# A change to a kernel

A Trainium2 kernel in raw Bass. Each change is traced through the code before it is run; then its result is given, and at the end why.

## The inputs

From the reference program:

~~~python
D_MODEL = 1024
BATCH = 1
SEQ = 256
DEPTH = 2
MEM_LEN = 256
D_FF = 2816
FFN_RES = 0.5
EPS = 1e-6
MIX_W = D_MODEL
CONV_W = D_MODEL // 4
CONV_LEN = 3
HG_HEAD_DIM = 64
HG_W = 3 * D_MODEL // 8
HG_HEADS = HG_W // HG_HEAD_DIM
HG_EXP_CLIP = 80.0
RW_HEAD_DIM = 64
RW_W = MIX_W - CONV_W - HG_W
RW_HEADS = RW_W // RW_HEAD_DIM
RW_DECAY_RANK = 64
RW_A_RANK = 64
RW_G_RANK = 128
RW_PROJ = 3 * RW_W + RW_DECAY_RANK + RW_A_RANK + RW_G_RANK
RW_SPLITS = (RW_W, 2 * RW_W, 3 * RW_W, 3 * RW_W + RW_DECAY_RANK, 3 * RW_W + RW_DECAY_RANK + RW_A_RANK)
RW_DECAY_SCALE = 0.606531
RW_GN_EPS = 64e-5
CONV_PROJ = 3 * CONV_W
HG_PROJ = 4 * HG_W
IN_W = CONV_PROJ + HG_PROJ + RW_PROJ
CHUNK = 64
XA_HEADS = 4
XA_HEAD_DIM = D_MODEL // XA_HEADS
GRID_W = 64
CTX_LEN = 256
HEAD_DIM = 128
FNET_GROUPS = 4
FNET_GROUP_DIM = 64
FNET_WIDTH = FNET_GROUPS * FNET_GROUP_DIM
GQA_Q_HEADS = 6
GQA_KV_HEADS = 2
GQA_GROUP = GQA_Q_HEADS // GQA_KV_HEADS
ROPE_THETA = 10000.0
Q_BLOCK = 128
def setup_inputs(seed=0):
    out = dict(first_inputs(seed))
    for name, value in second_inputs(seed + 1).items():
        if name != "x":
            out[name + "_2"] = value
    return out
def setup_inputs(seed=0):
    import zlib
    import numpy as np
    out = dict(_drawn_inputs(seed))
    spreads = {}
    factors = {'ffn1_norm': 2.772,
     'conv_b': 3.194,
     'hgrn_lb_logits': 6.384,
     'hgrn_norm': 4.091,
     'rwkv_k_k': 5.999,
     'rwkv_ln_w': 4.628,
     'rwkv_ln_b': 4.461,
     'xattn_norm': 8.0,
     'mem_norm': 7.251,
     'ffn2_norm': 4.092,
     'ctx_2': 3.701,
     'b_mod_2': 2.718,
     'ab_q_norm_2': 8.0,
     'ab_k_norm_2': 8.0,
     'na_rpb_2': 8.0}
    for name, (base, spread) in spreads.items():
        noise = np.random.default_rng([zlib.crc32(name.encode()), seed]).standard_normal(out[name].shape)
        drawn = base * np.exp(spread * noise) if base else spread * noise
        out[name] = jnp.asarray(drawn.astype(out[name].dtype))
    for name, factor in factors.items():
        out[name] = (out[name] * factor).astype(out[name].dtype)
    return out
~~~

## The kernel

This version passes the check below. Parts that the changes do not touch are left out, as marked.

~~~python
from contextlib import ExitStack
import numpy as np
import concourse.bass as bass
from concourse import mybir
F32 = mybir.dt.float32
U32 = mybir.dt.uint32
F32R = mybir.dt.float32r
ALU = mybir.AluOpType
ACT = mybir.ActivationFunctionType
AX = mybir.AxisListType
CH = 32
NSLOT = 3
NHI = 2
D = 1024
KT = 8
# ... lines 16 to 23 left out
class Queue:
    def __init__(self, name, chain):
        self.name, self.chain, self.ops, self.n, self.sem = name, chain, [], 0, None
    def __call__(self, fn, *after, inc=True, chain=None):
        waits = flat(after)
        if (self.chain if chain is None else chain) and self.n:
            waits.append((self, self.n))
        if inc:
            self.n += 1
        self.ops.append([waits, fn, inc])
        return (self, self.n) if inc else None
    def mark(self):
        if not self.ops[-1][2]:
            self.ops[-1][2] = True
            self.n += 1
        return (self, self.n)
    def raw(self, fn, *after):
        self.ops.append([flat(after) + ([(self, self.n)] if self.chain and self.n else []), fn, False])
    def dma(self, dst, src, arrival, *after):
        self.raw(lambda e: e.dma_start(dst, src).then_inc(arrival.sem, 16), *after)
        arrival.n += 1
        return (arrival, 16 * arrival.n)
    def play(self, eng):
        seen = {}
        for waits, fn, inc in self.ops:
            for q, v in waits:
                if seen.get(q.sem, 0) < v:
# ... lines 51 to 64 left out
class Arrival:
    def __init__(self, sem):
        self.sem, self.n = sem, 0
class Banks:
    def __init__(self, banks):
        self.banks, self.i, self.left = banks, 0, {}
# ... lines 71 to 74 left out
    def leave(self, b, *tok):
        self.left[id(b)] = flat(tok)
class Stream:
    def __init__(self, ring, ring_r, hiring_r, sems, pe, dve, idle):
        self.ring, self.ring_r, self.hiring_r, self.pe, self.dve, self.idle = ring, ring_r, hiring_r, pe, dve, idle
        self.arrivals = [Arrival(s) for s in sems]
# ... lines 81 to 92 stand in the diff
        if c in self.ahead:
            at = self.ahead.pop(c)[1]
            for op in self.dve.ops[at - 2:at]:
                op[0], op[1] = [w for w in op[0] if w[0] is self.dve], self.idle
    def blocks(self, key, r0, c0, n=1):
        at = len(self.specs)
        assert at % CH + n <= CH
        for j in range(n):
            self.specs.append((key, r0, c0 + 128 * j))
        c = at // CH
        if at % CH == 0:
            if c:
                self.released[c - 1] = self.pe.mark()
            if self.plain:
                self.cancel(c)
                self.after = self.arrived(c)
            else:
                if c not in self.ahead:
                    self.split(c)
                self.after = self.ahead[c][0]
                self.split(c + 1)
        a, b = 128 * (at % CH), 128 * (at % CH + n)
        if self.plain:
            return self.ring[:, CH * 128 * (c % NSLOT) + a:CH * 128 * (c % NSLOT) + b], [self.after]
        lo = self.ring_r[:, CH * 128 * (c % NSLOT) + a:CH * 128 * (c % NSLOT) + b]
        hi = self.hiring_r[:, CH * 128 * (c % NHI) + a:CH * 128 * (c % NHI) + b]
        return (hi, lo), [self.after]
    def pause(self, ready, fn):
        self.align(CH)
# ... lines 122 to 132 stand in the diff
    def mode(self, plain):
        self.align(CH)
        self.plain = plain
def plan_params():
    out, n = {}, 0
    for l in range(2):
        for name, w in (("ffn1_norm", 8), ("mix_norm", 8), ("xattn_norm", 8), ("mem_norm", 8), ("ffn2_norm", 8),
                        ("conv_w", 6), ("conv_b", 2), ("lbl", 3), ("hgrn_norm", 3), ("mu", 11), ("w0", 3), ("a0", 3),
                        ("k_k", 3), ("k_a", 3), ("r_k", 3), ("ln_w", 3), ("ln_b", 3), ("ln1_g", 8), ("ln1_b", 8),
# ... lines 142 to 156 left out
def make_consts():
# ... lines 158 to 187 left out
    lev = []
    for q in range(7):
        h = 1 << q
        same = (i[:, None] // (2 * h)) == (i[None, :] // (2 * h))
# ... lines 192 to 202 left out
    col = np.arange(64)
# ... lines 204 to 208 left out
def build(nc, x_t, mem_t, ctx_t, params, consts, na_bias, wexp, xd, yd, out, stop):
    es = ExitStack()
    with es:
# ... lines 212 to 218 left out
        ring, ring_r = sb_both("ring", (NSLOT + NHI) * CH * 128)
        PT_ = sb("params_sb", NP)
        CT_ = sb("consts_sb", NC)
        small = sb("small", 512)
# ... lines 223 to 233 left out
        NA = 51828 - (NSLOT + NHI) * CH * 128 - NP - NC - 512
        arena_at = -(-nc.sbuf_base // 32) * 32
        arena, arena_r = sb_both("arena", NA)
# ... lines 237 to 239 left out
        psb = [es.enter_context(nc.psum_tensor(f"ps{i}", [128, 512], F32)) for i in range(8)]
        PE = Queue("pe", False)
        DVE = Queue("dve", True)
        ACTQ = Queue("act", True)
        POOL = Queue("pool", True)
        for q in (PE, DVE, ACTQ, POOL):
            q.sem = es.enter_context(nc.semaphore(f"s_{q.name}"))
        W = Stream(ring[:, 0:NSLOT * CH * 128], ring_r[:, 0:NSLOT * CH * 128],
                   ring_r[:, NSLOT * CH * 128:(NSLOT + NHI) * CH * 128],
                   [es.enter_context(nc.semaphore(f"s_w{i}")) for i in range(NSLOT)], PE, DVE,
# ... lines 250 to 256 left out
        A_rows = Arrival(es.enter_context(nc.semaphore("s_rows")))
        A_g = [Arrival(es.enter_context(nc.semaphore(f"s_gather{i}"))) for i in range(2)]
        A_out = Arrival(es.enter_context(nc.semaphore("s_out")))
        got_par, got_con, got_x, got_mem = [(a, 16) for a in (A_par, A_con, A_x, A_mem)]
# ... lines 261 to 273 stand in the diff
            o = pplan[name if l is None else (name, l)][0]
            return PT_[:, o + j:o + j + n]
        def con(name, j=0, n=None):
            o, w = cplan[name]
            return CT_[:, o + j:o + j + (w if n is None else n)]
        ident = con("ident")
        def barrier():
            toks = [(q, q.n) for q in (DVE, ACTQ, POOL) if q.n]
            if PE.ops:
                toks.append(PE.mark())
            return toks
        def ew(q, fn, *after, **kw):
            return q(fn, *after, **kw)
        def mm(ps, lhsT, rhs, start, stop, *after, inc=False):
            return PE(lambda e: e.matmul(ps, lhsT=lhsT, rhs=rhs, start=start, stop=stop, skip_group_check=True), *after, inc=inc)
# ... lines 289 to 295 left out
        class Halves:
            def __init__(self, lo, hi):
                self.lo, self.hi, self.tok = lo, hi, {}
            def make(self, k, *after, q=None):
                src, lo, hi = self.lo(k), as_r(self.lo(k)), as_r(self.hi(k))
                t = DVE(lambda e: e.tensor_copy(hi, src), *after)
                self.tok[k] = tt(q or DVE, lo, src, hi.bitcast(F32), ALU.subtract, t)
                return self.tok[k]
            def at(self, k, a=0, b=None):
                s_ = slice(a, b)
                return as_r(self.hi(k))[:, s_], as_r(self.lo(k))[:, s_]
        def tr(ps, src, *after, inc=False, n=128):
            return PE(lambda e: e.transpose(ps, src, ident[0:n, 0:n]), *after, inc=inc)
        def tt(q, out_, a, b, op, *after, **kw):
            return q(lambda e: e.tensor_tensor(out_, a, b, op), *after, **kw)
        def ts(q, out_, a, s1, s2, o0, o1, *after, **kw):
            if s2 is None:
                return q(lambda e: e.tensor_scalar(out_, a, s1, None, o0), *after, **kw)
            return q(lambda e: e.tensor_scalar(out_, a, s1, s2, o0, o1), *after, **kw)
        def stt(out_, a, s, b, o0, o1, *after, **kw):
            return DVE(lambda e: e.scalar_tensor_tensor(out_, a, s, b, o0, o1), *after, **kw)
        def v3(ap, w):
            return ap.rearrange("p (k w) -> p k w", w=w)
        def act(out_, a, f, *after, bias=0.0, scale=1.0, acc=None, **kw):
            if acc is not None:
                return ACTQ(lambda e: e.activation(out_, a, f, bias=bias, scale=scale, accum_out=acc), *after, **kw)
            return ACTQ(lambda e: e.activation(out_, a, f, bias=bias, scale=scale), *after, **kw)
        def cp(q, out_, a, *after, **kw):
            if q is ACTQ:
                return q(lambda e: e.copy(out_, a), *after, **kw)
            return q(lambda e: e.tensor_copy(out_, a), *after, **kw)
        B = Banks(psb)
# ... lines 328 to 340 left out
        def power(ap, p, *after):
            t = after
            if p < 0:
                t = DVE(lambda e: e.reciprocal(ap, ap), *after)
            return act(ap, ap, ACT.Sqrt, t)
# ... lines 346 to 348 left out
        def rmsnorm(src, dst, gain, tmp, rs, ready, n=256, halves=None):
# ... lines 350 to 361 left out
        X = lambda k: Xr.v(256 * k, 256)
        U = lambda k: Ur.v(256 * k, 256)
# ... lines 364 to 368 left out
        class Normed:
            def __init__(self, name, l):
                self.gain = lambda k: par(name, l, k)
                self.h = Halves(U, lambda k: Ur.v(2048 + 256 * k, 256))
                self.rs = mrow[:, 0:256]
                self.sq_tok = {}
            def add(self, k, *ready):
                hi, lo = as_r(self.h.hi(k)), as_r(U(k))
# ... lines 377 to 386 left out
            def scale(self, out_, ps, *after):
                return tt(DVE, out_, ps, self.rs, ALU.mult, self.rs_tok, *after)
        def ffn(l, which, pre, nxt):
# ... lines 390 to 392 left out
            S = Reg(8192 + 2 * FT * 256, 2048)
# ... lines 394 to 423 left out
        MB, MF = psb[7], psb[6]
        def modulation(l, f):
            cs = small[:, 400:416]
            t = act(cs, par("c", None, 0, 16), ACT.Silu, f, got_par)
            yield
            left = DVE(lambda e: e.memset(MB[:, :], 0.0), f)
            for n in range(12):
                for k in range(KT):
                    W.align(4)
                    wb, a = W.blocks(("w_mod", l), 128 * k, 512 * n, 4)
                    j = 32 * (k % 4)
                    tm = mm(MB[j:j + 2, :], cs[:, 2 * k:2 * k + 2], wb, k < 4, k >= 4, left, a, t, inc=k == KT - 1)
                    if k == 3:
                        yield
                tr_ = cp(ACTQ, mrow[:, :], MB[:, :], tm, left)
                yield
                yield
                for m in range(4):
                    tm = mm(MF[:, 2 * m:2 * m + 2], mrow[:, 128 * m:128 * m + 128], con("sel"), True, True, tr_, left,
                            inc=m == 3)
                yield
                bm = par("b_mod", l, 4 * n, 4).rearrange("p (m o) -> p m o", o=1).broadcast_to([128, 4, 2])
                md = modv[:, 96 * l + 8 * n:96 * l + 8 * n + 8]
                left = tt(DVE, md.rearrange("p (m o) -> p m o", o=2), MF[:, 0:8].rearrange("p (m o) -> p m o", o=2),
                          bm, ALU.add, tm)
                if n // 2 in (1, 4):
                    left = ts(DVE, md, md, 1.0, None, ALU.add, None)
                yield
        class Filler:
            gen, due = None, 0.0
            def start(self, gen):
                self.gen = gen
                B.banks = psb[0:6]
                B.i = 0
            def step(self, n=1):
                self.due += n
                while self.due >= 1:
                    self.due -= 1
                    if self.gen is not None and next(self.gen, "end") == "end":
                        self.gen = None
# ... lines 464 to 466 left out
        FILL = Filler()
        def mixer(l, pre, nxt):
            uh = pre.h
            Pr = Reg(8192, 29 * 256)
            P = lambda j, n=1: Pr.v(256 * j, 256 * n)
            Yr = Reg(8192 + 7424, 2048)
            Y = lambda j, n=1: Yr.v(256 * j, 256 * n)
            wk = 8192 + 7424 + 2048
            def evac(m, ps, t):
                return pre.scale(P(m), ps[:, 0:256], t)
            pt = linear(("w_mix_in", l), 0, 0, 29, uh, evac, between=pre.finish)
            W.mode(True)
            W2, wa = W.blocks(("w2a2", l), 0, 0, 3)
            G2, wa2 = W.blocks(("rwkv_g2", l), 0, 0, 3)
            wa = [wa, wa2]
            W.align(CH)
            wsm = Reg(6400, 768).v()
            tw2 = cp(POOL, wsm[:, 0:384], W2, wa, pt)
            tw2 = cp(POOL, wsm[:, 384:768], G2, wa)
# ... lines 486 to 511 stand in the diff
                t = tt(DVE, X(m), ps[:, 0:256], X(m), ALU.add, t)
                nxt.add(m, t)
                return t
            linear(("w_mix_out", l), 0, 0, KT, yh, evac2, f)
            return mem
        def transpose_tiles(srcs, dst, q, *after):
            last = None
            for g in range(0, len(srcs), 4):
                ps, w = B.take()
                m = len(srcs[g:g + 4])
                for j, s in enumerate(srcs[g:g + 4]):
                    t = tr(ps[:, 128 * j:128 * j + 128], s, w, after, inc=j == m - 1)
# ... lines 524 to 529 stand in the diff
            XL = [Reg(o + 768 * 4, 768), Reg(o + 768 * 5, 768)]
            ATT = Reg(o + 768 * 6, 1536)
            A0 = Reg(o + 768 * 8, 768)
            VT = Reg(4096, 768)
            OT = Reg(4096 + 768, 768)
            GG = Reg(4096 + 1536, 768)
# ... lines 536 to 544 stand in the diff
                tl = tt(DVE, s[:, 3:6], par("lbl", 0, 0, 3), s[:, 0:3], ALU.subtract)
                tl = tt(DVE, s[:, 6:9], par("lbl", 1, 0, 3), s[:, 0:3], ALU.subtract)
                te = act(s[:, 9:15], s[:, 3:9], ACT.Exp, tl)
                tl = tt(DVE, s[:, 15:18], s[:, 9:12], s[:, 12:15], ALU.add, te)
# ... lines 549 to 552 left out
                tl = tt(DVE, s[:, 18:21], s[:, 18:21], s[:, 9:12], ALU.subtract)
                tl = ts(DVE, s[:, 18:21], s[:, 18:21], 0.0, None, ALU.max, None)
                tl = ts(DVE, s[:, 21:24], s[:, 18:21], -1.0, 1.0, ALU.mult, ALU.add)
                tl = ts(DVE, T2.v(), Fl, -1.0, 80.0, ALU.mult, ALU.min)
                te = act(T2.v(), T2.v(), ACT.Exp, tl)
                for j in range(3):
                    tj = T2.v(256 * j, 256)
                    tl = ts(DVE, tj, tj, s[:, 18 + j:19 + j], 1.0, ALU.mult, ALU.add, te)
# ... lines 561 to 616 stand in the diff
                    oh = ps[:, 64 * h:64 * h + 64]
                    v = lambda bb: VT.v(384 * bb + 64 * h, 64)
                    at = lambda bb: ATT.v(384 * (2 * (h % 2) + bb) + 128 * (h // 2), 128)
                    if b == 0:
                        t = mm(oh, at(0), v(0), True, True, ready_att, tv, w, inc=h == 5)
# ... lines 622 to 647 stand in the diff
                return src[p0:p0 + 64, o:o + 128]
            k, q = xk.v(), (Q if xq is None else xq.v())
            def both(src_b, dst_b):
                bk = [B.take() for _ in range(2)]
                for j in range(3):
                    for g, (ps, w) in enumerate(bk):
                        t = mm(ps[:, 128 * j:128 * j + 128], half(k, 2 * j + g, src_b), half(q, 2 * j + g, dst_b), True, True,
                               ready, w, inc=j == 2)
                        bk[g] = (ps, t if j == 2 else w)
                return bk
            if lev == 8:
                for g, (ps, t) in enumerate(both(0, 1)):
# ... lines 660 to 665 stand in the diff
            for b in range(2):
                for hp, (ps, t) in enumerate(both(b, b)):
                    a = ATT.t(128, 384 * (2 * hp + b), 384)
                    s3 = v3(ps[:, 0:384], 128)
                    if lev == 7:
                        t = tt(DVE, a, s3, m3, ALU.mult, t)
# ... lines 672 to 692 stand in the diff
            t2 = act(GD, GD, ACT.Sigmoid)
            for j in range(3):
                ps, w = B.take()
# ... lines 696 to 711 stand in the diff
                t = DVE(lambda e, c=c: e.tensor_tensor_scan(E.v(128 * c, 128), T1.v(0, 128), LW.v(128 * c, 128), 0.0,
                                                            ALU.mult, ALU.add))
            mid = small[:, 40:46]
# ... lines 715 to 721 stand in the diff
            for j in range(3):
                ps, w = B.take()
                t = mm(ps[:, 0:256], con("hones"), T1.v(256 * j, 256), True, True, w, t, inc=True)
                t = ts(DVE, EM.v(256 * j, 256), ps[:, 0:256], 1e-24, None, ALU.max, None, t)
# ... lines 726 to 731 stand in the diff
            for j in range(3):
                t = stt(T1.v(256 * j, 256), R[:, 256 * j:256 * j + 256], par("r_k", l, j), K[:, 256 * j:256 * j + 256],
                        ALU.mult, ALU.mult)
            for j in range(3):
                ps, w = B.take()
# ... lines 737 to 743 stand in the diff
            t = act(LW.v(), E.v(), ACT.Exp)
            sc0 = small[:, 48:51]
            t = tt(DVE, v3(sc0, 1), v3(E.v(), 256)[:, :, 127:128], v3(mid, 2)[:, :, 1:2], ALU.add, t)
            tsc = act(sc0, sc0, ACT.Exp, t)
            tt(DVE, A.v(), KK.v(), A.v(), ALU.mult)
            tt(DVE, A.v(), A.v(), EM.v(), ALU.mult)
            stt(KK.v(), KK.v(), -1.0, T1.v(), ALU.mult, ALU.mult)
# ... lines 751 to 760 stand in the diff
                return mask.rearrange("p (o w) -> p o w", o=1).broadcast_to([128, 4, 128])
            def pairs(g, l_, r_, *after):
                bk = [B.take() for _ in range(2)]
                for c in range(2):
                    for hp, (ps, w) in enumerate(bk):
                        tk = mm(ps[:, 128 * c:128 * c + 128], hd(l_, hp, g, c), hd(r_, hp, g, c), True, True, w, after,
                                inc=c == 1)
                        if c:
                            bk[hp] = (ps, tk)
                return bk
            def masked(dst, banks, mask):
                for hp, (ps, tk) in enumerate(banks):
                    t1 = tt(DVE, dst.t(128, 256 * hp, 256), v3(ps[:, 0:256], 128),
                            mask.rearrange("p (o w) -> p o w", o=1).broadcast_to([128, 2, 128]), ALU.mult, tk)
# ... lines 775 to 777 left out
            for g in range(3):
                LT, XX, XT, ZZ = G3[g]
                masked(LT, pairs(g, BH, AH, t), con("strict"))
                t1 = tt(DVE, XT.t(128), LT.t(128), bc(con("lev", 0, 128)), ALU.mult)
# ... lines 782 to 790 stand in the diff
                    LT, XX, XT, ZZ = G3[g]
                    tc = tt(POOL, CT[g].t(128), LT.t(128), bc(con("lev", 128 * (lev - 1), 128)), ALU.mult, xdone[g],
                            cdone.get(g))
                    ps, w = B.take()
                    for i in range(4):
                        s = slice(128 * i, 128 * i + 128)
                        tk = mm(ps[:, s], CT[g].v()[:, s], XX.v()[:, s], True, True, w, tc, xdone[g], inc=i == 3)
                    cdone[g] = tk
                    tz = cp(ACTQ, ZZ.v(), ps[:, :], tk)
                    B.leave(ps, tz)
                    psx = None
                    if lev < 7:
# ... lines 803 to 809 left out
                        tk2 = mm(ps[:, s], ZZ.v()[:, s], XT.v()[:, s], True, True, w, tz, inc=i == 3)
                    if lev < 7:
                        t1 = tt(DVE, XX.v(), XX.v(), psx[:, :], ALU.add, tk2)
                        B.leave(psx, t1)
# ... lines 814 to 820 stand in the diff
            tm, ts0, tu, tu2 = {}, {}, {}, {}
            for g in range(3):
                LT, XX, XT, ZZ = G3[g]
                for dst, l_, r_, mask in ((ZZ, KH, AH, "strict"), (XX, BH, RH, "incl"), (LT, KH, RH, "incl")):
                    tm[g] = masked(dst, pairs(g, l_, r_, xdone[g]), con(mask))
# ... lines 826 to 829 left out
            for c in range(2):
                for g in range(3):
                    LAK = G3[g][3]
# ... lines 833 to 851 left out
                if c == 0:
                    for g in range(3):
# ... lines 854 to 856 left out
                        ts0[g] = stt(S0[g], ps[:, 0:128], sc0[:, g:g + 1], con("hones"), ALU.mult, ALU.mult, tk, tsc)
                        B.leave(ps, ts0[g])
                for g in range(3):
                    MRB, MRK = G3[g][1], G3[g][0]
# ... lines 861 to 865 left out
                               w, ts0[g])
                        mm(o_, inst(MRB, hp, c), UB[g][1][:, 64 * hp:64 * hp + 64], c == 0, False, w, tu2[g])
                        tk = mm(o_, inst(MRK, hp, c), vv(c, g, hp), False, True, inc=hp == 1)
                    ty = cp(DVE, YT.v(384 * c + 128 * g, 128), ps[:, 0:128], tk)
# ... lines 870 to 900 stand in the diff
            last = []
            nj = len(jobs)
            def cols(i):
                o = 200 + 4 * (i % 8)
                return small[:, o:o + 1], small[:, o + 1:o + 2], small[:, o + 2:o + 3]
            raw = {}
            def scores_of(i):
                qs, ks, vs, n, bias, outs = jobs[i]
# ... lines 909 to 911 left out
                raw[i] = (ps, t)
            def exp_of(i):
                qs, ks, vs, n, bias, outs = jobs[i]
# ... lines 915 to 917 left out
                if bias is None:
                    t = DVE(lambda e, mx=mx, s=ps[:, 0:n]: e.tensor_reduce(mx, s, AX.X, ALU.max), t, chain=False)
                    t = ts(DVE, nm, mx, -scale, None, ALU.mult, None)
                    te = act(p, ps[:, 0:n], ACT.Exp, t, left_p.get(i - 2), bias=nm, scale=scale, acc=sm)
                else:
# ... lines 923 to 928 left out
                    te = act(p, p, ACT.Exp, t, bias=nm, acc=sm)
# ... lines 930 to 945 left out
            def values(i):
                qs, ks, vs, n, bias, outs = jobs[i]
# ... lines 948 to 977 left out
        def xattn(l, pre, mem, nxt):
# ... lines 979 to 997 left out
            tq = linear(("xattn_wq", l), 0, 0, KT, uh, lambda m, ps, t: pre.scale(Qr.v(256 * m, 256), ps[:, 0:256], t),
# ... lines 999 to 1002 left out
            for n in range(2):
                bk = [B.take() for _ in range(2)]
# ... lines 1005 to 1031 left out
        for l in range(2):
# ... lines 1033 to 1038 left out
            if l == 1:
                CX = Reg(22528, 2048)
                POOL.dma(CX.v(), ctx_t, A_ctx, barrier())
# ... lines 1042 to 1054 left out
        def u2_halves(hi, n=NT):
            return Halves(lambda k: U2(k, 0, n), lambda k: hi.v(n * k, n))
        def modulate(l, sec, halves, ready, parts=None):
# ... lines 1058 to 1093 left out
        def token_major(key, spans, toks, dsts, xs, *after):
            bk = [B.take() for _ in toks]
# ... lines 1096 to 1115 left out
        def mixer_ab(l, f):
# ... lines 1117 to 1131 left out
            def scale(m):
# ... lines 1133 to 1152 left out
            f = barrier()
            GC, GS, FF = sub(6144, 512), sub(6656, 512), sub(7168, 512)
            for s in range(2):
                for dst, m in ((GC, "dc"), (GS, "ds")):
# ... lines 1157 to 1161 left out
                    tg = cp(DVE, dst.v(), ps[:, :], t)
# ... lines 1163 to 1186 left out
            t = barrier()
# ... lines 1188 to 1191 left out
        def mixer_na(l, f):
# ... lines 1193 to 1195 left out
            Q, K = sub(0, 2048), sub(2048, 4096)
            V = sub(6144, 4096)
            key = ("na_w_in", 0)
            tq = linear(key, 0, 0, KT, uh,
# ... lines 1200 to 1220 left out
            t = barrier()
# ... lines 1222 to 1225 left out
        def moe(l, nt, f):
# ... lines 1227 to 1236 left out
            XH = [sub(6144 + 1024 * i, 1024) for i in range(2)]
# ... lines 1238 to 1368 left out
            f = barrier()
# ... lines 1370 to 1379 left out
            YT = XTb[0]
# ... lines 1381 to 1411 left out
        def section(l, nt, b0, b1, enter, rows, spq, token_of, pair_of, XB, XTb, XH, YB, SUM, AT):
            def s(name):
                return es.enter_context(nc.semaphore(f"{name}_{l}_{b0}"))
            P, Dv, Ac, Po = Queue("pe", False), Queue("dve", True), Queue("act", True), Queue("pool", True)
# ... lines 1416 to 1437 left out
            xt_tok, a_tok, xt_free, at_tok, turned = {}, {}, {}, {}, {}
# ... lines 1439 to 1441 left out
            def raw(n, t_=ring):
                return t_[:, 2048 * (n % NRAW):2048 * (n % NRAW) + 2048]
            def halve(part, i):
                n = place[part, i]
                m = 2 * i + (part == "b")
                hi, lo, src = hi_at[m % len(hi_at)], raw(n, ring_r), raw(n)
# ... lines 1448 to 1454 left out
            def turn(i):
                toks = []
                if stacked:
# ... lines 1458 to 1463 left out
                    hi, lo, p3 = x3[:, :, 0:S], x3[:, :, S:128], ps[:, :].rearrange("p (k w) -> p k w", w=S)
# ... lines 1465 to 1468 left out
                else:
                    bk = []
# ... lines 1471 to 1477 left out
                    for g, (ps, tg) in enumerate(bk):
                        hi, lo = as_r(XH[i % 2].v(512 * g, 512)), as_r(XTb[i % 2].v(512 * g, 512))
# ... lines 1480 to 1544 left out
            def fetch(i):
                Po.raw(lambda e: e.indirect_dma_start(
                    out=XB[i % 3].v()[0:S, :], out_offset=None, in_=xd,
                    in_offset=bass.IndirectOffsetOnAxis(ap=token_of[0:S, b0 + i:b0 + i + 1], axis=0),
                    bounds_check=128 * nt - 1, oob_is_err=False).then_inc(ax[i % 3].sem, 16), x_free.get(i - 3))
# ... lines 1550 to 1592 left out
            def load(eng):
                for n, (part, i) in enumerate(items):
# ... lines 1595 to 1599 left out
                    eng.dma_start(raw(n), src[:, o:o + 2048]).then_inc(aw[n % NRAW].sem, 16)
# ... lines 1601 to 1637 left out
        end = barrier()
# ... lines 1639 to 1642 left out
        def _(sp):
# ... lines 1644 to 1647 left out
            for c in range(nchunk):
# ... lines 1649 to 1653 left out
                if c >= NSLOT and W.released.get(c - NSLOT, (0, 0))[1] > wait:
                    wait = W.released[c - NSLOT][1]
                    sp.wait_ge(PE.sem, wait)
                s = c % NSLOT
                sp.dma_start(ring[:, s * CH * 128:(s + 1) * CH * 128], stream[c]).then_inc(W.arrivals[s].sem, 16)
# ... lines 1659 to 1725 left out
    def get(key):
        if key not in src:
            if key[0] == "w2a2":
                src[key] = np.concatenate([np.asarray(d["rwkv_w2"][key[1]]), np.asarray(d["rwkv_a2"][key[1]])], 0)
            else:
                a = np.asarray(d[names.get(key[0], key[0])])
                for i in key[1:]:
                    a = a[i]
                src[key] = a
        return src[key]
# ... lines 1736 to 1751 left out
    row, col = t // 64, t % 64
# ... lines 1753 to 1780 left out
~~~

## The check

Each version is built for the chip and then run in the instruction-level simulator with its race detector on. The run must end, and the outputs must be finite and agree with the reference within bounds. A version can fail by a data race, a semaphore race, a deadlock, NaN or inf, wrong values, a read of memory that it has not written, or a refusal by the build. The simulator fills memory that was never written with NaN and refuses most reads of bytes that still belong to an earlier tile.

## Change 1, to the kernel above

~~~diff
--- before.py
+++ after.py
@@ -81,12 +81,12 @@
         self.specs, self.released, self.breaks, self.ahead, self.plain = [], {}, {}, {}, False
     def arrived(self, c):
         return (self.arrivals[c % NSLOT], 16 * (c // NSLOT + 1))
-    def split(self, c):
+    def split(self, c, *after):
         n = CH * 128
         raw = self.ring[:, n * (c % NSLOT):n * (c % NSLOT) + n]
         lo = self.ring_r[:, n * (c % NSLOT):n * (c % NSLOT) + n]
         hi = self.hiring_r[:, n * (c % NHI):n * (c % NHI) + n]
-        self.dve(lambda e: e.tensor_copy(hi, raw), self.arrived(c), self.released.get(c - NHI))
+        self.dve(lambda e: e.tensor_copy(hi, raw), self.arrived(c), self.released.get(c - NHI), after)
         tok = self.dve(lambda e: e.tensor_tensor(lo, raw, hi.bitcast(F32), ALU.subtract))
         self.ahead[c] = (tok, len(self.dve.ops))
     def cancel(self, c):
@@ -122,11 +122,11 @@
         c = len(self.specs) // CH
         self.cancel(c)
         self.breaks[c] = (ready, fn)
-    def prepare(self):
+    def prepare(self, *after):
         c = len(self.specs) // CH
         assert len(self.specs) % CH == 0 and not self.plain
         if c not in self.ahead:
-            self.split(c)
+            self.split(c, after)
     def align(self, n):
         while len(self.specs) % n:
             self.specs.append((None, 0, 0))
@@ -261,13 +261,13 @@
         got_ctx, got_bias = (A_ctx, 16), (A_bias, 16)
         LOADS = []
         class Reg:
-            def __init__(self, base, n):
-                assert base + n <= NA, (base, n, NA)
-                self.base, self.n = base, n
+            def __init__(self, base, n, of=None):
+                assert base + n <= (NA if of is None else of.shape[1]), (base, n, NA)
+                self.base, self.n, self.of = base, n, arena if of is None else of
             def v(self, o=0, n=None):
                 n = self.n - o if n is None else n
                 assert o + n <= self.n
-                return arena[:, self.base + o:self.base + o + n]
+                return self.of[:, self.base + o:self.base + o + n]
             def t(self, w, o=0, n=None):
                 return self.v(o, n).rearrange("p (k w) -> p k w", w=w)
         def par(name, l=None, j=0, n=1):
@@ -486,26 +486,58 @@
             W2, G2, wa = wsm[:, 0:384], wsm[:, 384:768], [tw2]
             f = barrier()
             FILL.start(modulation(l, f) if stop >= 9 else iter(()))
-            Z = Reg(wk, 520)
+            spare = ring[:, NSLOT * CH * 128:(NSLOT + NHI) * CH * 128]
+            ha = hgrn(l, P, Y, wk, f)
+            upto(ha, "logs")
+            Z = Reg(6144, 520, spare)
             z = Z.t(260)
             t = DVE(lambda e: e.memset(Z.v(0, 520), 0.0), f)
             t = tt(DVE, z[:, :, 2:258], P(2, 2).rearrange("p (k w) -> p k w", w=256), P(4, 2).rearrange("p (k w) -> p k w", w=256), ALU.mult)
-            T = Reg(wk + 520, 512)
+            T = Reg(6144 + 520, 512, spare)
             for j in range(2):
                 tj = T.v(256 * j, 256)
                 ts(DVE, tj, z[:, j, 0:256], par("conv_w", l, j), par("conv_b", l, j), ALU.mult, ALU.add)
                 stt(tj, z[:, j, 1:257], par("conv_w", l, 2 + j), tj, ALU.mult, ALU.add)
                 stt(tj, z[:, j, 2:258], par("conv_w", l, 4 + j), tj, ALU.mult, ALU.add)
-                tt(DVE, Y(j), tj, P(j), ALU.mult)
-            f = barrier()
-            hgrn(l, P, Y, wk, f)
-            f = barrier()
-            rwkv(l, P, Y, Pr, wk, W2, G2, wa, f)
+                tconv = tt(DVE, Y(j), tj, P(j), ALU.mult)
+            rb = rwkv(l, P, Y, Yr, wk, W2, G2, wa, spare, [f, tconv])
+            FILL.step(4)
+            upto(rb, "mixed")
+            FILL.step(4)
+            upto(ha, "scanned")
+            upto(rb, "gates")
+            FILL.step(6)
+            upto(ha, "gates")
+            upto(rb, "scanned")
+            FILL.step(6)
+            upto(ha, "turned")
+            upto(rb, "keys")
+            FILL.step(6)
+            upto(rb, "bonus")
+            upto(ha, "level")
+            upto(rb, "hats")
+            FILL.step(4)
+            upto(ha, "level")
+            upto(rb, "turned")
+            FILL.step(4)
+            for g in range(3):
+                upto(rb, "first")
+                upto(ha, "level")
+                FILL.step(1)
+            for i in range(18):
+                upto(rb, "inverse")
+                upto(ha, "level")
+                FILL.step(0.5)
+            upto(ha, "end")
+            YH = Reg(22528, 2048)
+            yh = Halves(Y, lambda k: YH.v(256 * k, 256))
+            got_a = PE.mark()
+            for k in range(5):
+                yh.make(k, got_a)
+            upto(rb, "end")
             f = barrier()
             B.banks = psb
-            YH = Reg(wk, 2048)
-            yh = Halves(Y, lambda k: YH.v(256 * k, 256))
-            for k in range(KT):
+            for k in range(5, KT):
                 yh.make(k, f)
             mem = memory_squares(l, f)
             def evac2(m, ps, t):
@@ -524,6 +556,10 @@
                 last = cp(q, dst(g, m), ps[:, 0:128 * m], t)
                 B.leave(ps, last)
             return last
+        def upto(steps, tag):
+            for x in steps:
+                if x == tag:
+                    break
         def hgrn(l, P, Y, wk, f):
             o = wk
             LF, BB, T1, T2 = [Reg(o + 768 * i, 768) for i in range(4)]
@@ -536,9 +572,10 @@
             Q, Fl, Vv, Gt = P(6, 3), P(9, 3), P(12, 3), P(15, 3)
             act(T1.v(), Fl, ACT.Abs, f)
             t = act(T1.v(), T1.v(), ACT.Exp, scale=-1.0)
-            t = act(T1.v(), T1.v(), ACT.Ln, bias=1.0)
+            tlog = act(T1.v(), T1.v(), ACT.Ln, bias=1.0)
+            yield "logs"
             t = ts(DVE, LF.v(), Fl, 0.0, None, ALU.min, None, f)
-            t = tt(DVE, LF.v(), LF.v(), T1.v(), ALU.subtract, (ACTQ, ACTQ.n))
+            t = tt(DVE, LF.v(), LF.v(), T1.v(), ALU.subtract, tlog)
             if l == 1:
                 s = small
                 tl = tt(DVE, s[:, 0:3], par("lbl", 0, 0, 3), par("lbl", 1, 0, 3), ALU.max)
@@ -561,56 +598,61 @@
                 tl = power(T2.v(), 0.5, tl)
                 te = act(T2.v(), T2.v(), ACT.Ln, tl)
                 t = stt(LF.v(), T2.v(), 2.0, LF.v(), ALU.mult, ALU.add, te)
+            one = T1.v(0, 256)
+            t = DVE(lambda e: e.memset(one, 1.0), tlog)
             for j in range(3):
-                one = T1.v(0, 256)
-                if j == 0:
-                    t = DVE(lambda e: e.memset(T1.v(0, 256), 1.0), (ACTQ, ACTQ.n))
-                t = DVE(lambda e, j=j, one=one: e.tensor_tensor_scan(BB.v(256 * j, 256), one, LF.v(256 * j, 256), 0.0,
-                                                                    ALU.mult, ALU.add))
-            tk = act(Fl, Fl, ACT.Sigmoid, t, scale=-1.0)
+                t = DVE(lambda e, j=j: e.tensor_tensor_scan(BB.v(256 * j, 256), one, LF.v(256 * j, 256), 0.0,
+                                                            ALU.mult, ALU.add))
+            tscan = t
+            yield "scanned"
+            tk = act(Fl, Fl, ACT.Sigmoid, tscan, scale=-1.0)
+            tq = act(T2.v(), Q, ACT.Sigmoid)
+            tg = act(GG.v(), Gt, ACT.Sigmoid)
             if l == 1:
                 for j in range(3):
                     tk = ts(DVE, P(9 + j), P(9 + j), small[:, 21 + j:22 + j], None, ALU.mult, None, tk)
-            tq = act(T2.v(), Q, ACT.Sigmoid, (DVE, DVE.n))
-            tg = act(GG.v(), Gt, ACT.Sigmoid)
             tq = tt(DVE, Q, Q, T2.v(), ALU.mult, tq)
             for j in range(3):
                 tg2 = stt(GG.v(256 * j, 256), Gt[:, 256 * j:256 * j + 256], par("hgrn_norm", l, j), GG.v(256 * j, 256),
                           ALU.mult, ALU.mult, tg)
             ready = [tq, tk, tg2]
+            yield "gates"
             tv = transpose_tiles([Vv[:, 256 * j + 128 * b:256 * j + 128 * b + 128] for b in range(2) for j in range(3)],
                                  lambda g, m: VT.v(128 * g, 128 * m), DVE, f)
-            acc = {}
+            yield "turned"
             left_x = {}
-            qn = Fl
             def views(lev):
                 blk = 1 << lev
                 return [r.rearrange("p (n b) -> p n b", b=blk) for r in (BB.v(), XL[lev % 2].v(), T2.v(), Q, Fl)]
+            used_e = [ready]
             def decays(lev):
                 blk, h = 1 << lev, 1 << (lev - 1)
                 b4, x4, e4, q4, k4 = views(lev)
                 ref = b4[:, :, h - 1:h].broadcast_to([128, 768 // blk, blk])
-                t = tt(DVE, e4, b4, ref, ALU.subtract, ready, (ACTQ, ACTQ.n))
+                t = tt(DVE, e4, b4, ref, ALU.subtract, ready, used_e[0])
                 act(x4[:, :, h:], e4[:, :, h:], ACT.Exp, t, left_x.get(lev % 2))
-                return act(x4[:, :, 0:h], e4[:, :, 0:h], ACT.Exp, scale=-1.0)
+                used_e[0] = act(x4[:, :, 0:h], e4[:, :, 0:h], ACT.Exp, scale=-1.0)
+                return used_e[0]
             def times(lev, t):
                 h = 1 << (lev - 1)
                 b4, x4, e4, q4, k4 = views(lev)
                 tt(DVE, x4[:, :, h:], x4[:, :, h:], q4[:, :, h:], ALU.mult, t)
                 return tt(DVE, x4[:, :, 0:h], x4[:, :, 0:h], k4[:, :, 0:h], ALU.mult, t)
-            FILL.step(4)
-            t = times(8, decays(8))
+            te = decays(8)
+            yield "level"
+            t = times(8, te)
             for lev in range(8, 0, -1):
                 if lev > 1:
                     te = decays(lev - 1)
                 else:
                     kq = XL[0]
                     tdiag = cp(DVE, kq.v(), Fl, left_x.get(0))
-                scores(XL[lev % 2], XL[lev % 2], lev, t, acc, ATT, A0, T1, left_x)
+                yield from scores(XL[lev % 2], XL[lev % 2], lev, t, ATT, A0, left_x)
                 if lev > 1:
                     t = times(lev - 1, te)
-            scores(kq, None, 0, tdiag, acc, ATT, A0, T1, left_x, Q)
+            yield from scores(kq, None, 0, tdiag, ATT, A0, left_x, Q)
             ready_att = (DVE, DVE.n)
+            bk = []
             for b in range(2):
                 ps, w = B.take()
                 for h in range(6):
@@ -622,26 +664,26 @@
                     else:
                         mm(oh, A0.v(384 * (h % 2) + 128 * (h // 2), 128), v(0), True, False, ready_att, tv, w)
                         t = mm(oh, at(1), v(1), False, True, inc=h == 5)
-                FILL.step(2)
-                ob = OT.v(384 * b, 384)
-                cp(DVE, ob, ps[:, 0:384], t)
-                B.leave(ps, (DVE, DVE.n))
-                sq6 = T1.v(0, 384)
-                tt(DVE, sq6, ob, ob, ALU.mult)
-                s6 = small[:, 32:38]
-                DVE(lambda e, sq6=sq6, s6=s6: e.tensor_reduce(s6, v3(sq6, 64), AX.X, ALU.add))
-                t = ts(DVE, s6, s6, 1.0 / 64, 1e-6, ALU.mult, ALU.add)
-                t = power(s6, -0.5, t)
-                t = tt(DVE, v3(ob, 64), v3(ob, 64), s6.rearrange("p (h o) -> p h o", o=1).broadcast_to([128, 6, 64]),
-                       ALU.mult, t)
+                t = cp(DVE, OT.v(384 * b, 384), ps[:, 0:384], t)
+                B.leave(ps, t)
+            yield "level"
+            s12 = small[:, 24:36]
+            tt(DVE, T1.v(), OT.v(), OT.v(), ALU.mult)
+            DVE(lambda e: e.tensor_reduce(s12, v3(T1.v(), 64), AX.X, ALU.add))
+            t = ts(DVE, s12, s12, 1.0 / 64, 1e-6, ALU.mult, ALU.add)
+            t = power(s12, -0.5, t)
+            yield "level"
+            t = tt(DVE, v3(OT.v(), 64), v3(OT.v(), 64), v3(s12, 1).broadcast_to([128, 12, 64]), ALU.mult, t)
+            for b in range(2):
                 ps, w = B.take()
                 for j in range(3):
-                    t = tr(ps[:, 128 * j:128 * j + 128], ob[:, 128 * j:128 * j + 128], w, t, inc=j == 2)
+                    tk = tr(ps[:, 128 * j:128 * j + 128], OT.v(384 * b + 128 * j, 128), w, t, inc=j == 2)
                 g3 = GG.t(256)[:, :, 128 * b:128 * b + 128]
                 y3 = v3(Y(2, 3), 256)[:, :, 128 * b:128 * b + 128]
-                t = tt(DVE, y3, v3(ps[:, 0:384], 128), g3, ALU.mult, t)
-                B.leave(ps, t)
-        def scores(xk, xq, lev, ready, acc, ATT, A0, T1, left_x, Q=None):
+                tk = tt(DVE, y3, v3(ps[:, 0:384], 128), g3, ALU.mult, tk)
+                B.leave(ps, tk)
+            yield "level"
+        def scores(xk, xq, lev, ready, ATT, A0, left_x, Q=None):
             def half(src, h, b):
                 p0 = 64 * (h % 2)
                 o = 256 * (h // 2) + 128 * b
@@ -660,6 +702,7 @@
                     t = cp(DVE, A0.v(384 * g, 384), ps[:, 0:384], t)
                     B.leave(ps, t)
                 left_x[lev % 2] = PE.mark()
+                yield "level"
                 return
             mask = ident if lev == 0 else con("lev", 128 * (lev - 1), 128)
             m3 = mask.rearrange("p (o w) -> p o w", o=1).broadcast_to([128, 3, 128])
@@ -672,21 +715,24 @@
                     else:
                         t = DVE(lambda e, a=a, s3=s3: e.copy_predicated(a, m3.bitcast(U32), s3), t)
                     B.leave(ps, t)
-                FILL.step(1)
-            left_x[lev % 2] = PE.mark()
-        def rwkv(l, P, Y, Pr, wk, W2, G2, wa, f):
-            o8 = 8192
-            LW, E, A, G, KK, BON = [Reg(o8 + 768 * i, 768) for i in range(6)]
-            T1, EM = Reg(4096, 768), Reg(4096 + 768, 768)
-            YT = Reg(2048, 768)
-            G3 = [[Reg(wk + 2048 * g + 512 * i, 512) for i in range(4)] for g in range(3)]
-            DD = Reg(wk, 11 * 256)
+                if b:
+                    left_x[lev % 2] = PE.mark()
+                yield "level"
+        def rwkv(l, P, Y, Yr, wk, W2, G2, wa, spare, f):
+            A, LW = Reg(2048, 768), Reg(2048 + 768, 768)
+            E, G = Reg(8192, 768), Reg(8192 + 768, 768)
+            KK, BON = Reg(Yr.base + 1280, 768), Reg(wk, 768)
+            YT = E
+            T1, EM = Reg(6144, 768, spare), Reg(6144 + 768, 768, spare)
+            G3 = [[Reg(2048 * g + 512 * i, 512, spare) for i in range(4)] for g in range(3)]
+            DD = Reg(0, 11 * 256, spare)
             pf = v3(P(18, 11), 256)
             d3 = DD.t(256)
             tt(DVE, d3[:, :, 1:], pf[:, :, 0:255], pf[:, :, 1:], ALU.subtract, f)
             ts(DVE, d3[:, :, 0:1], pf[:, :, 0:1], -1.0, None, ALU.mult, None)
             for j in range(11):
                 t = stt(P(18 + j), DD.v(256 * j, 256), par("mu", l, j), P(18 + j), ALU.mult, ALU.add)
+            yield "mixed"
             R, K, V = P(18, 3), P(21, 3), P(24, 3)
             WD, GD = P(27), P(28)
             t1 = act(WD[0:64, :], WD[0:64, :], ACT.Tanh, t)
@@ -696,16 +742,16 @@
                 t = mm(ps[:, 0:256], W2[0:64, 128 * j:128 * j + 128], WD[0:64, :], True, True, w, wa, t2, inc=True)
                 t = act(LW.v(256 * j, 256), ps[:, 0:256], ACT.Sigmoid, t, bias=par("w0", l, j))
                 B.leave(ps, t)
-                FILL.step(1)
                 ps, w = B.take()
                 t = mm(ps[:, 0:256], W2[64:128, 128 * j:128 * j + 128], WD[64:128, :], True, True, w, inc=True)
                 t = act(A.v(256 * j, 256), ps[:, 0:256], ACT.Sigmoid, t, bias=par("a0", l, j))
                 B.leave(ps, t)
                 ps, w = B.take()
                 t = mm(ps[:, 0:256], G2[:, 128 * j:128 * j + 128], GD, True, True, w, inc=True)
-                tg = act(G.v(256 * j, 256), ps[:, 0:256], ACT.Copy, t)
+                tg = act(G.v(256 * j, 256), ps[:, 0:256], ACT.Copy, t, f)
                 B.leave(ps, tg)
             ta = tg
+            yield "gates"
             t = ts(DVE, LW.v(), LW.v(), -DECAY, None, ALU.mult, None, ta)
             DVE(lambda e: e.memset(T1.v(0, 128), 1.0), f)
             for c in range(6):
@@ -715,7 +761,7 @@
             e6 = E.t(128)
             cp(DVE, v3(mid, 1), e6[:, :, 63:64])
             tt(DVE, e6, e6, v3(mid, 1).broadcast_to([128, 6, 128]), ALU.subtract)
-            FILL.step(2)
+            yield "scanned"
             for j in range(3):
                 ts(DVE, KK.v(256 * j, 256), K[:, 256 * j:256 * j + 256], par("k_k", l, j), None, ALU.mult, None)
             t = tt(DVE, T1.v(), KK.v(), KK.v(), ALU.mult)
@@ -726,6 +772,7 @@
                 B.leave(ps, t)
             t = power(EM.v(), -0.5, t)
             tt(DVE, KK.v(), KK.v(), EM.v(), ALU.mult, t)
+            yield "keys"
             for j in range(3):
                 ts(DVE, T1.v(256 * j, 256), A.v(256 * j, 256), -1.0, par("k_a", l, j), ALU.add, ALU.mult)
             stt(K, T1.v(), 1.0, K, ALU.add, ALU.mult)
@@ -737,7 +784,7 @@
                 tb = mm(ps[:, 0:256], con("hones"), T1.v(256 * j, 256), True, True, w, t, inc=True)
                 tb = tt(DVE, BON.v(256 * j, 256), ps[:, 0:256], V[:, 256 * j:256 * j + 256], ALU.mult, tb)
                 B.leave(ps, tb)
-            FILL.step(2)
+            yield "bonus"
             t = tt(DVE, T1.v(), E.v(), LW.v(), ALU.subtract)
             t = act(T1.v(), T1.v(), ACT.Exp, t)
             t = act(EM.v(), E.v(), ACT.Exp, scale=-1.0)
@@ -751,10 +798,12 @@
             tt(DVE, K, K, EM.v(), ALU.mult)
             t = tt(DVE, R, R, LW.v(), ALU.mult)
             AH, BH, KH, RH = KK.v(), A.v(), K, R
+            yield "hats"
             BT, KTt, VT = LW, T1, EM
             for src, dst in ((BH, BT), (KH, KTt), (V, VT)):
                 tv = transpose_tiles([src[:, 256 * j + 128 * b:256 * j + 128 * b + 128] for b in range(2) for j in range(3)],
                                      lambda g, m, dst=dst: dst.v(128 * g, 128 * m), DVE, t)
+            yield "turned"
             def hd(src, hp, g, c):
                 return src[64 * hp:64 * hp + 64, 256 * g + 128 * c:256 * g + 128 * c + 128]
             def bc(mask):
@@ -782,9 +831,9 @@
                 t1 = tt(DVE, XT.t(128), XT.t(128), id4, ALU.add)
                 masked(XX, pairs(g, AH, BH, t), con("lev0t"))
                 t1 = tt(DVE, XX.t(128), XX.t(128), id4, ALU.add)
-                FILL.step(1)
+                yield "first"
             xdone = {g: (DVE, DVE.n) for g in range(3)}
-            CT = [Reg(2048 + 768, 512), Reg(o8 - 2048, 512), Reg(o8 - 1536, 512)]
+            CT = [Reg(7680, 512, spare), Reg(2048 + 1536, 512), Reg(6400, 512)]
             cdone = {}
             for lev in range(2, 8):
                 for g in range(3):
@@ -814,7 +863,7 @@
                     t1 = tt(DVE, XT.v(), XT.v(), ps[:, :], ALU.add, tk2)
                     B.leave(ps, t1)
                     xdone[g] = t1
-                    FILL.step(1)
+                    yield "inverse"
             SM = Reg(7168, 1024)
             UB = [[SM.v(256 * g, 128), SM.v(256 * g + 128, 128)] for g in range(3)]
             S0 = [small[:, 64:192], SM.v(768, 128), SM.v(896, 128)]
@@ -870,31 +919,34 @@
                     B.leave(ps, ty)
             FILL.finish()
             W.mode(False)
-            W.prepare()
             got_y = PE.mark()
+            m12, q12 = small[:, 52:64], small[:, 192:204]
+            m12b = v3(m12, 1).broadcast_to([128, 12, 64])
+            q12b = v3(q12, 1).broadcast_to([128, 12, 64])
+            y12, tmp = v3(YT.v(), 64), A.v()
+            DVE(lambda e: e.tensor_reduce(m12, y12, AX.X, ALU.add), got_y)
+            ts(DVE, m12, m12, 1.0 / 64, None, ALU.mult, None)
+            tt(DVE, y12, y12, m12b, ALU.subtract)
+            tt(DVE, tmp, YT.v(), YT.v(), ALU.mult)
+            DVE(lambda e: e.tensor_reduce(q12, v3(tmp, 64), AX.X, ALU.add))
+            t = ts(DVE, q12, q12, 1.0 / 64, 64e-5, ALU.mult, ALU.add)
+            t = power(q12, -0.5, t)
+            t = tt(DVE, y12, y12, q12b, ALU.mult, t)
+            bk = []
             for b in range(2):
-                yb = YT.v(384 * b, 384)
-                m6, q6 = small[:, 52:58], small[:, 58:64]
-                tmp = T1.v(0, 384)
-                m6b = v3(m6, 1).broadcast_to([128, 6, 64])
-                q6b = v3(q6, 1).broadcast_to([128, 6, 64])
-                DVE(lambda e, yb=yb: e.tensor_reduce(m6, v3(yb, 64), AX.X, ALU.add), got_y)
-                ts(DVE, m6, m6, 1.0 / 64, None, ALU.mult, None)
-                tt(DVE, v3(yb, 64), v3(yb, 64), m6b, ALU.subtract)
-                tt(DVE, tmp, yb, yb, ALU.mult)
-                DVE(lambda e, tmp=tmp: e.tensor_reduce(q6, v3(tmp, 64), AX.X, ALU.add))
-                t = ts(DVE, q6, q6, 1.0 / 64, 64e-5, ALU.mult, ALU.add)
-                t = power(q6, -0.5, t)
-                t = tt(DVE, v3(yb, 64), v3(yb, 64), q6b, ALU.mult, t)
                 ps, w = B.take()
                 for j in range(3):
-                    t = tr(ps[:, 128 * j:128 * j + 128], yb[:, 128 * j:128 * j + 128], w, t, inc=j == 2)
-                for j in range(3):
+                    tk = tr(ps[:, 128 * j:128 * j + 128], YT.v(384 * b + 128 * j, 128), w, t, inc=j == 2)
+                bk.append((ps, tk))
+            W.prepare(got_y)
+            for j in range(3):
+                for b, (ps, tk) in enumerate(bk):
                     s = slice(256 * j + 128 * b, 256 * j + 128 * b + 128)
-                    yj = Y(5, 3)[:, s]
-                    t = ts(DVE, yj, ps[:, 128 * j:128 * j + 128], par("ln_w", l, j), par("ln_b", l, j), ALU.mult, ALU.add, t)
-                    tt(DVE, yj, yj, BON.v()[:, s], ALU.add)
-                    tt(DVE, yj, yj, G.v()[:, s], ALU.mult)
+                    ts(DVE, Y(5, 3)[:, s], ps[:, 128 * j:128 * j + 128], par("ln_w", l, j), par("ln_b", l, j), ALU.mult, ALU.add,
+                       tk)
+                tt(DVE, Y(5 + j), Y(5 + j), BON.v(256 * j, 256), ALU.add)
+                tt(DVE, Y(5 + j), Y(5 + j), G.v(256 * j, 256), ALU.mult)
+            for ps, tk in bk:
                 B.leave(ps, (DVE, DVE.n))
         def attention(jobs, scale, pbuf, ptbuf, *after):
             left_p, left_pt, exp_tok, p_tok, pt_tok = {}, {}, {}, {}, {}
~~~

### Trace

1. The diff, in order.
 - `split`/`prepare` take extra waits, and `Reg` gains `of`.
 - The mixer places Z and T in `spare`, the 8192 columns of the hi ring. It drives `hgrn` and `rwkv` as generators, moves YH to 22528 and makes Y(0..4) early.
 - `hgrn`: yields, explicit tokens, `small[:, 24:36]`, norm over both halves.
 - `scores` becomes a generator.
 - `rwkv`: new homes for A, LW, E, G, KK, BON, YT, T1, EM, G3, DD and CT.
 - The tail normalises both token halves of the 6 heads at once, with `W.prepare(got_y)` placed later.

2. Space in `spare`. NHI*CH*128 = 2*32*128 = 8192. Z is 6144..6663 and T is 6664..7175. DD is 0..2815 and G3 is 0..6143. T1 is 6144..6911, EM 6912..7679 and CT[0] 7680..8191. The sum ends exactly at 8192, so the new `Reg` assert holds. DD gives way to G3, and Z/T give way to T1/EM, on the DVE chain.

3. Does a stream split still write `spare` during the mixer? `W.mode(True)` sets plain, and the next `blocks` calls `cancel(c)`, which turns the pending pair of DVE ops into idle. Plain chunks never split. Earlier hi reads by PE precede `f = barrier()`, and the Z memset waits `f`. No split touches the area until `prepare`.

4. Does `W.prepare(got_y)` overwrite live data? The hi copy lands on half of `spare`: G3, or part of G3 with T1/EM/CT[0]. PE readers of all of these precede `got_y = PE.mark()`. POOL's CT products and ACT's ZZ copies were consumed by PE products that DVE waited for. After `prepare` the tail reads only PSUM, BON, G, Y and params. `tmp` is A in the arena, not T1. Closed by `got_y` and the DVE chain.

5. Arena ranges, with wk = 8192+7424+2048 = 17664.
 - `hgrn`: LF 17664..18431, BB 18432..19199, T1 19200..19967, T2 19968..20735, XL 20736..22271, ATT 22272..23807, A0 23808..24575, VT 4096..4863, OT 4864..5631, GG 5632..6399.
 - `rwkv`: A 2048..2815, LW 2816..3583, CT[1] 3584..4095, E 8192..8959, G 8960..9727, KK 16896..17663, BON 17664..18431, CT[2] 6400..6911, SM 7168..8191.
 
 The only overlap between the two is BON on LF. LF's last reader is the scan before "scanned", on DVE. BON is written on DVE in the later "bonus" phase, so the order holds.

6. E and G lie on P(0..5), which the convolution reads. E is written by DVE after it. G is written by ACT, and `act(G..., t, f)` carries `[f, tconv]`, where `tconv` is the last convolution product. KK lies on Y(5..7), while conv and `hgrn` write Y(0..4). YT = E: ACT's reads of E feed results that DVE waits for before YT is written, and PE never reads E.

7. CT[2] over wsm: W2/G2 are read by PE in the gates phase. POOL waits `xdone[g]`, which follows later PE products, and the Trainium skill (TensorE page) states that matmuls complete in program order. CT[1] replaces old squares in `SPARE`, whose readers precede `f`.

8. Can a bank be taken by one generator while the other still holds it without a `leave`? `scores` leaves both banks of each `both(...)` before `yield "level"`. The two attention products leave before their yield. The gates, keys and bonus phases and `transpose_tiles` leave inside each loop. "inverse" comes after `B.leave(ps, t1)`, with `psx` left too. `masked` has lines left out at its end; the passing code uses the same helper without any yield inside it. The final two banks are held without a yield. No stale take is visible. MF/MB are outside `psb[0:6]`.

9. Tags and counts. `break` in `upto` leaves the generator alive, because `ha` and `rb` hold it. `hgrn` "level" yields: 1 after decays(8), 1 for level 8, 14 for levels 7..1, 2 for level 0, then 3, so 21 in all. Calls: 2 + 3 + 18 = 23, and an exhausted generator is harmless. `rwkv` gives 3 "first" and 6*3 = 18 "inverse", matching the loops. `upto(rb, "end")` runs the rest.

10. Decays and XL.
 - Level 8: ACT writes XL[0], the times step multiplies it, and then decays(7) writes T2 after `used_e[0]`, the last ACT reader.
 - decays(6) waits `left_x[0]`, set by level 8's scores.
 - Level 1: decays is skipped, and `cp(DVE, kq.v(), Fl, left_x.get(0))` waits level 2's mark.
 - Level 0 reads XL[0] after `tdiag`.
 
 `left_x` for lower levels is set at b=1, before its yield, so later PE work from the other generator does not weaken it.

11. The dropped waits in `hgrn`. The T2 sigmoid follows `tk` on the chained ACT queue, and `tk` waits `tscan`, after all DVE reads of T2. The `one` memset waits `tlog`, the last ACT write of T1, and the LF subtract that reads T1 precedes it on DVE. In l == 1 `tk` becomes the DVE product and enters `ready`.

12. YH at 22528 overlays ATT and A0. Early `make` for k = 0..4 writes 22528..23807 and waits `got_a`, marked after `upto(ha, "end")`, so PE has read ATT. ATT's writers are DVE, in order. Y(0..4) are complete on DVE by then. k = 5..7 come after the barrier. Whether `memory_squares` or the start of `xattn` uses 22528..24575 while `w_mix_out` reads YH is decided in lines left out; nothing printed shows a conflict.

13. Small columns: `s` 0:24, `s12` 24:36, `mid` 40:46, `sc0` 48:51, `m12` 52:64, S0[0] 64:192, `q12` 192:204, `cs` 400:416. They are disjoint, and attention's columns from 200 come later. The layout of OT and YT is 384b+64h, matching `v3(...,64)`. GpSimd operands stay in SBUF, as the skill requires.

14. Deadlock: every token names an operation already queued. `prepare` waits arrival c, whose load needs a release from chunk c-3, already recorded. The nested `after` tuple goes through `flat`, whose body is left out; nested lists already pass through it (`wa` inside `after`). Semaphores only rise, and the added waits use existing thresholds.

15. The forecast is a pass. The riskiest new access is the split into `spare` at the tail, closed by `W.prepare(got_y)`; the BON/LF overlap is closed by the DVE chain. The remaining doubt is the hidden users of 22528..24575.

Verdict before the run: it passes the check (chance of passing: 77 in 100).

### Result

The version failed with a data race.

~~~text
RaceCondition: Single-core race (core 0)
WRITE(ring) without proper synchronization with prior op WRITE(ring) that updates s_w0 to 144, but this WRITE only waited on s_w0 >= 128. Both are SDMA packets (numbered per (queue, engine) ring, over the whole run, in the order their producers registered them): prior is packets on HWDGE queue of SP (qSPDynamicHW) engines 0,1,2,3,4,5,6,7,8,9,10,11,12,13,14,15 (#27 on engine 0); current is packets on HWDGE queue of SP (qSPDynamicHW) engines 0,1,2,3,4,5,6,7,8,9,10,11,12,13,14,15 (#30 on engine 0): same ring (engine 0), but no packet from #27 up to (not including) #30 carries DMB or WB, and a bit [cut]
Prior Instruction I-106 :  SP DMACopy wait:S[s_pe]>=81 out=[dt.float32@ring_set:[[20480, 128], [1, 4096]]] in=[dt.float32@stream_dram_set+12582912:[[4096, 128], [1, 4096]]] queue=qSPDynamicHW mode=Copy oob_is_err=True cce_op=AluOpType.bypass single_packet=False ant_dge_precooked=True  update:S[s_w0]+=16
Current Instruction I-111 :  SP DMACopy out=[dt.float32@ring_set:[[20480, 128], [1, 4096]]] in=[dt.float32@stream_dram_set+14155776:[[4096, 128], [1, 4096]]] queue=qSPDynamicHW mode=Copy oob_is_err=True cce_op=AluOpType.bypass single_packet=False ant_dge_precooked=True  update:S[s_w0]+=16
~~~

## Trying a fix

By stream offset over 128*4096, the prior load I-106 is chunk 24 (12582912) and the current load I-111 is chunk 27 (14155776), both slot 0. The wait s_pe>=81 is I-106's; I-111 prints none. Chunk 24 raises s_w0 to 16*(24//3+1) = 144. It is likely the w2a2/rwkv_g2 chunk, which only POOL reads, copying it to wsm. For this load the SP loop waits only for `W.released` on PE, and `released[24]` is `PE.mark()` at modulation's first block. Formerly hgrn's transposes, waiting f and so POOL, preceded that mark. The change's first `FILL.step(4)` comes before any new PE work, so the mark repeats `released[23]` and orders nothing. SP must wait for the second POOL copy. A wait in the loop needs no dummy PE product, keeps the interleaving and serves both layers.

~~~diff
--- before.py
+++ after.py
@@ -80,4 +80,5 @@
         self.arrivals = [Arrival(s) for s in sems]
         self.specs, self.released, self.breaks, self.ahead, self.plain = [], {}, {}, {}, False
+        self.copied = {}
     def arrived(self, c):
         return (self.arrivals[c % NSLOT], 16 * (c // NSLOT + 1))
@@ -484,4 +485,5 @@
             tw2 = cp(POOL, wsm[:, 0:384], W2, wa, pt)
             tw2 = cp(POOL, wsm[:, 384:768], G2, wa)
+            W.copied[len(W.specs) // CH - 1] = tw2[1]
             W2, G2, wa = wsm[:, 0:384], wsm[:, 384:768], [tw2]
             f = barrier()
@@ -1707,4 +1709,6 @@
                     wait = W.released[c - NSLOT][1]
                     sp.wait_ge(PE.sem, wait)
+                if c - NSLOT in W.copied:
+                    sp.wait_ge(POOL.sem, W.copied[c - NSLOT])
                 s = c % NSLOT
                 sp.dma_start(ring[:, s * CH * 128:(s + 1) * CH * 128], stream[c]).then_inc(W.arrivals[s].sem, 16)
~~~

POOL's second copy follows the first and both wait for the chunk's arrival, so SP's wait orders chunk 27 after s_w0 reaches 144 and after both reads. `W.align(CH)` makes `len(W.specs) // CH - 1` that chunk. The copies need only chunks already loaded and work queued earlier, so no cycle forms; no space is added. The risk left is a second fault that this one hid, chiefly YH at 22528 against users in left-out lines. Chance of passing: 83 in 100.

The patched version passed the check.

The run confirms that SP's wait on `POOL.sem` closes the race and that no further fault showed in the check; the patched version was not run on a chip. It cures the fault: the load into the slot now follows POOL's copies. Nothing of the interleaving is given up, and both layers are covered. Which chunk holds `w2a2` was partly a guess at left-out lines, marked as likely; the passing run bears it out, since the patch adds a wait only to the load that reuses that chunk's slot in each layer. No other POOL reader of a plain chunk is printed.

## Why change 1 failed

The code's release protocol decides the case: a slot may be reloaded only after its real reader, while `mark()` adds nothing if the last PE op is already marked. Before the change, PE work queued behind the barrier stood between POOL's copies and the mark. The Trainium skill (DMA page) says DMAs on one queue are not ordered without a semaphore wait, and nothing held the reload until POOL had read the slot, so a chip could lose these weights too; not run.

The trace in hindsight. Step 14 stopped short: "whose load needs a release from chunk c-3, already recorded" answers the deadlock question for `prepare`, but a recorded release was then taken as a valid one. Step 15 was false: it forecast a pass and named the split at the tail as the riskiest access, while the fault lay in the stream's own load. The missing question was which engine reads each chunk and whether the mark covers that reader.

Step 7 came near, with POOL and wsm, but checked only later overwrites of wsm, not POOL's read of the ring slot. Step 3 asked only about the hi ring.

The printed code shows it. `mark()` increments only `if not self.ops[-1][2]`, and `barrier()` has already called it. From there through `upto(ha, "logs")` and the convolution, up to the first `FILL.step(4)`, only ACT and DVE work is queued. Modulation's second `next` then calls `W.blocks` before its first `mm`. Step 1 listed the yields without noting that the first filler step had moved ahead of the V transposes.

The counts in step 9 and the ranges in step 5 hold on recount.

To carry over. When filler work that advances a weight stream, or the work that stood before it, is moved, check for each chunk that the release mark falls on an op ordered after every real reader, or that the loader waits on that reader itself, especially where another engine reads the chunk and the mark may repeat an old count.
